# A change to a kernel

A Trainium2 kernel in raw Bass. Each change is traced through the code before it is run; then its result is given, and at the end why.

## The inputs

From the reference program:

~~~python
D_MODEL = 1024
BATCH = 1
SEQ = 256
DEPTH = 4
DEC_BATCH = 1
DEC_SEQ = 64
PAST_LEN = 128
CHUNK = 64
N_MIXERS = 3
N_A = (DEPTH + 2) // 3
N_B = (DEPTH + 1) // 3
N_C = DEPTH // 3
NORM_EPS = 1e-6
ROPE_THETA = 500000.0
Q_BLOCK = 128
A_HEADS = 16
A_HEAD_DIM = 64
A_KV_HEADS = 2
A_ROT = A_HEAD_DIM // 4
IDX_HEADS = 8
IDX_DIM = 64
IDX_ROT = IDX_DIM // 4
TOPK_MAX = 256
A_O_Q = A_HEADS * A_HEAD_DIM
A_O_K = A_O_Q + A_KV_HEADS * A_HEAD_DIM
A_O_V = A_O_K + A_KV_HEADS * A_HEAD_DIM
A_O_QI = A_O_V + IDX_HEADS * IDX_DIM
A_O_KI = A_O_QI + IDX_DIM
A_IN = A_O_KI + IDX_HEADS
B_HEAD_DIM = 64
B_HEADS = D_MODEL // B_HEAD_DIM
B_DECAY_LORA = 64
B_ICL_LORA = 64
B_GATE_LORA = 128
B_GN_EPS = 64e-5
C_HEADS = 16
C_NOPE = 64
C_ROPE = 32
C_V = 64
C_Q_RANK = 512
C_KV_RANK = 256
C_IN = C_Q_RANK + C_KV_RANK + C_ROPE
D_FF = 2816
CONV_W = 3
kernel_name = 'hybrid_dsa_rwkv7_mla_convffn_step'
F32 = jnp.float32
~~~

The reference program's inputs, by name, type and shape:

~~~text
x_prompt: float32 [1, 256, 1024]
x_sample: float32 [1, 64, 1024]
cache_a_k: float32 [2, 1, 128, 2, 64]
cache_a_v: float32 [2, 1, 128, 2, 64]
cache_a_idx: float32 [2, 1, 128, 64]
state_b_wkv: float32 [1, 1, 16, 64, 64]
state_b_shift: float32 [1, 1, 1024]
cache_c_latent: float32 [1, 1, 128, 256]
cache_c_rope: float32 [1, 1, 128, 32]
state_ffn_conv: float32 [4, 1, 2, 5632]
n_mix: float32 [4, 1024]
n_ffn: float32 [4, 1024]
n_final: float32 [1024]
a_w_in: float32 [2, 1024, 1864]
a_w_out: float32 [2, 1024, 1024]
b_mu: float32 [1, 6, 1024]
b_w_rkv: float32 [1, 3, 1024, 1024]
b_w0: float32 [1, 1024]
b_w1: float32 [1, 1024, 64]
b_w2: float32 [1, 64, 1024]
b_a0: float32 [1, 1024]
b_a1: float32 [1, 1024, 64]
b_a2: float32 [1, 64, 1024]
b_g1: float32 [1, 1024, 128]
b_g2: float32 [1, 128, 1024]
b_k_k: float32 [1, 1024]
b_k_a: float32 [1, 1024]
b_r_k: float32 [1, 16, 64]
b_ln_w: float32 [1, 1024]
b_ln_b: float32 [1, 1024]
b_w_out: float32 [1, 1024, 1024]
c_w_in: float32 [1, 1024, 800]
c_g_q: float32 [1, 512]
c_g_kv: float32 [1, 256]
c_w_uq: float32 [1, 512, 1536]
c_w_ukv: float32 [1, 256, 2048]
c_w_out: float32 [1, 1024, 1024]
f_w_up: float32 [4, 1024, 5632]
f_w_conv: float32 [4, 3, 5632]
f_b_conv: float32 [4, 5632]
f_w_down: float32 [4, 2816, 1024]
~~~

## The kernel

This version passes the check below. Parts that the changes do not touch are left out, as marked.

~~~python
from contextlib import ExitStack
import numpy as np
import concourse.bass as bass
from concourse import mybir
F32 = mybir.dt.float32
F32R = mybir.dt.float32r
ALU = mybir.AluOpType
ACT = mybir.ActivationFunctionType
AX = mybir.AxisListType
D, KD = 1024, 8
SEQ, DEC, PAST = 256, 64, 128
T = DEC + SEQ
KEYS = PAST + T
DEPTH, DFF = 4, 2816
# ... lines 15 to 18 left out
SLOT = 2304
# ... lines 20 to 22 left out
DECAY = -float(np.exp(np.float32(-0.5)))
# ... lines 24 to 26 left out
VOFF, _n = {}, 0
for _name, _rows in VECS:
    VOFF[_name] = _n
    _n += _rows
NVEC = _n
VGROUPS = -(-NVEC // 128)
# ... lines 33 to 39 stand in the diff
    _n += _w
NCONST = _n
def constants():
    c = np.zeros((128, NCONST), np.float32)
    def put(name, a):
        o, w = COFF[name]
        c[:a.shape[0], o:o + w] = a
    put("ident", np.eye(128))
    put("ones", np.ones((128, 128)))
    h = np.arange(128) // 64
# ... lines 50 to 87 left out
    in1 = np.arange(256)[None, :] < (((q + 128) // 64 + 1) * 64)[:, None]
    put("valid0", np.where(in0, 0.0, INVALID))
    put("valid1", np.where(in1, 0.0, INVALID))
    put("off0", np.where(in0, 0.0, OFF))
    put("off1", np.where(in1, 0.0, OFF))
    same = h[:, None] == h[None, :]
    r, s = np.arange(128)[:, None], np.arange(128)[None, :]
    sub = (r // 16) == (s // 16)
    put("m_diag", (same & sub & (s < r)).astype(np.float32))
    put("m_off", (same & ~sub & (s < r)).astype(np.float32))
# ... lines 98 to 103 stand in the diff
    put("eps", np.broadcast_to(np.array([EPS, 64e-5, 0.0], np.float32), (128, 3)))
    return c
class Slab:
    def __init__(self, kind, idx, kt, w, loads, chunks):
        self.kind, self.idx, self.kt, self.w, self.loads, self.chunks = kind, idx, kt, w, loads, chunks
        self.layer = None
def vec_rows(ap):
    names = "abcdef"[:len(ap.shape)]
    flat = ap if len(ap.shape) == 1 else ap.rearrange(f"{' '.join(names)} -> ({' '.join(names)})")
# ... lines 113 to 115 left out
def build(nc, i_, o_):
# ... lines 117 to 119 left out
    def cols(w, c0, n, k0=0, kt=None):
        kt = kt or w.shape[0] // 128
# ... lines 122 to 176 left out
    with ExitStack() as ctx:
        base = [-(-nc.sbuf_base // 64) * 64]
        def at(name, shape, dt, offset):
            return nc.alloc_sbuf_tensor_at(name, shape, dt, offset=offset)
        def size(shape):
            b = 4
            for x in shape[1:]:
                b *= x
            return -(-b // 64) * 64
        def sb(name, shape, dt=F32):
# ... lines 187 to 189 left out
        def sem(name):
# ... lines 191 to 193 left out
        V = sb("V", [128, VGROUPS * 128])
        raw_at = base[0]
# ... lines 196 to 198 left out
        x_at = base[0]
# ... lines 200 to 209 left out
        over = base[0]
# ... lines 211 to 219 left out
        def C(name, rows=128):
            o, w = COFF[name]
            return con[0:rows, o:o + w]
# ... lines 223 to 238 left out
        QT = take("QT", [128, 2, 2, T])
# ... lines 240 to 243 left out
        PT = take("PT", [128, 1024])
# ... lines 245 to 250 left out
        KT = take("KT", [128, 2, KEYS])
# ... lines 252 to 261 left out
        WI = take("WI", [128, 3, 8])
# ... lines 263 to 279 left out
        LATH, LATL = (t[:, 4 * T:4 * T + 2 * KEYS].rearrange("p (k n) -> p k n", k=2) for t in (XHf, XLf))
        take = region(over)
        HN = take("HN", [128, KD, T])
        XX = take("XX", [128, KD, T])
        MX = take("MX", [128, KD, T])
        R = take("R", [128, KD, T])
        K = take("K", [128, KD, T])
        VV = take("VV", [128, KD, T])
        LW = take("LW", [128, KD, T])
        A = take("A", [128, KD, T])
        G = take("G", [128, KD, T])
        LT = take("LT", [128, T])
        LTg = at("LTg", [128, T], F32, rms_at)
        Dend = take("Dend", [128, KD, 5])
        onemka = take("onemka", [128, KD])
        sho = take("sho", [128, 16])
        shot = take("shot", [16, 128])
        x_take = region(x_at)
        L1 = x_take("L1", [128, KD, 256])
        L2 = x_take("L2", [128, 2, D])
        SS = [at(f"SS{g}", [128, 4, 128], F32, a_) for g, a_ in enumerate((sq_at, rms_at))]
# ... lines 301 to 312 stand in the diff
            sem, "w_hi w_lo mm_done con_in vec_in x_in cache_in stored".split())
        (vt_ready, v_copied, xt_ready, x_done, sq_done, ssq_done, ms_done, rms_done, xn_done) = map(
            sem, "vt_ready v_copied xt_ready x_done sq_done ssq_done ms_done rms_done xn_done".split())
        (u_evac, c2_done, hist_done, ust_done, ffn_step, silu_done, g_done, ust_turned, ust_copied) = map(
            sem, "u_evac c2_done hist_done ust_done ffn_step silu_done g_done ust_turned ust_copied".split())
        (tile_evac, perm_done, cos_done, rope_done, turned, turned_in, rows_out, dots_done, relu_done, score_done,
         mask_done, mask_copied) = map(sem, ("tile_evac perm_done cos_done rope_done turned turned_in rows_out dots_done "
                                             "relu_done score_done mask_done mask_copied").split())
        (qk_done, max_done, exp_done, rsum_done, prob_done, pt_turned, pt_act, pt_dve, pv_done, oh_done, ol_done) = map(
            sem, "qk_done max_done exp_done rsum_done prob_done pt_turned pt_act pt_dve pv_done oh_done ol_done".split())
        rows_turned = sem("rows_turned")
        (dve_c, act_c, pool_c, pads_set, y_turned, y_copied) = map(
            sem, "dve_c act_c pool_c pads_set y_turned y_copied".split())
# ... lines 326 to 356 left out
        for layer in range(DEPTH):
            GAIN[norm_of[layer, "mix"]] = ("n_mix", layer)
            GAIN[norm_of[layer, "ffn"]] = ("n_ffn", layer)
        GAIN[norm_final] = ("n_final", 0)
        TILES = ((0, 64), (64, 128), (192, 128))
        (mix_done, rkv_evac, lora_in, lora_mid, lora_act, lora_out, lora_evac, shift_set, shift_turned, shift_out) = map(
# ... lines 363 to 386 stand in the diff
            if "d" in e_:
                d_ += 1
                DVE_AT[z_] = d_
# ... lines 390 to 399 stand in the diff
        block = ctx.enter_context(nc.Block())
        @block.sync
        def _(sp):
            sp.dma_start(con[:, :], i_["const"]).then_inc(con_in, 16)
            xs, xp = i_["x_sample"][0], i_["x_prompt"][0]
            sp.dma_start(xin[0:64, 0, :], xs).then_inc(x_in, 16)
            sp.dma_start(xin[:, 1, :], xp[0:128]).then_inc(x_in, 16)
            sp.dma_start(xin[:, 2, :], xp[128:256]).then_inc(x_in, 16)
            def load(n, f=None, i=None):
                s = slabs[n]
                for dst, src in s.loads:
                    sp.dma_start(raw[n % 2][:, 0:s.kt * s.w].rearrange("p (k w) -> p k w", w=s.w)[:, :, dst:dst + src.shape[2]],
                                 src).then_inc(w_raw[n % 2], 16)
# ... lines 413 to 417 left out
            while n < N:
# ... lines 419 to 421 left out
                if s.kind == "up":
                    layer = s.layer
                    w = i_["f_w_up"][layer]
                    with sp.Fori(0, NF // 2) as i:
                        for j in range(2):
                            wait_free(i * 2 + (n + j))
                            dst = raw[(n + j) % 2][:, 0:2048].rearrange("p (k w) -> p k w", w=256)
                            for h in range(2):
                                src = w[:, bass.ds((i * 2 + j) * 128 + h * DFF, 128)].rearrange("(k p) n -> p k n", p=128)
# ... lines 431 to 440 left out
        r_, e_, q_, w_ = 0, 0, 0, 0
# ... lines 442 to 453 left out
        def _(pool):
            chain = Chain(pool, pool_c)
# ... lines 456 to 493 left out
            def ffn(layer):
                F0 = NF * layer
                st = V[:, VOFF["state_ffn_conv"] + layer * 88:VOFF["state_ffn_conv"] + layer * 88 + 88].rearrange(
# ... lines 497 to 518 left out
            def pool_rwkv(layer):
                s0 = first_slab[layer, "mix"]
                pool.wait_ge(mm_done, done_after[s0 + 11])
                for dst, src in ((L1[:, :, 0:64], i_["b_w1"][0].rearrange("(k p) n -> p k n", p=128)),
# ... lines 523 to 525 left out
                    pool.dma_start(dst, src).then_inc(lora_in, 16)
# ... lines 527 to 530 left out
                flat = LW[:, :, :].rearrange("p k n -> p (k n)")
                pool.tensor_scalar(flat, flat, DECAY, None, ALU.mult).then_inc(lw_done, 1)
                pool.wait_ge(lora_evac, 24)
                for g in range(2):
                    ins = pool.memset(SS[g][:, :, :], 0.0)
                chain(ins)
                for g in range(2):
                    for e in range(2):
                        src = i_["state_b_wkv"][0, 0].rearrange("(g q e) i j -> g e i q j", g=2, e=2)[g, e]
# ... lines 540 to 564 stand in the diff
                                    store(dst, stg[64 * e:64 * e + 64, :, 64 * e:64 * e + 64])
                                else:
                                    pool.dma_start(dst, stg[64 * e:64 * e + 64, :, 64 * e:64 * e + 64]).then_inc(state_stored, 16)
            def pool_mla(layer):
                E, Rb, Q = E0[layer], R0[layer], Q0[layer]
                pool.wait_ge(x_done, 8 * xs_of[norm_of[layer, "mix"]] + 8)
                chain(pool.memset(cr[:, :], 0.0))
# ... lines 572 to 593 left out
            for layer in range(DEPTH):
                mixer, inst = layer % 3, layer // 3
                if mixer == 0:
# ... lines 597 to 605 left out
                    for z, (c, n_) in enumerate(TILES):
                        pool.wait_ge(rows_out, ROWS_BEFORE[layer] + z + 1)
                        if z == 0:
                            dst = [o_[q][inst, 0] for q in ("a_k_sample", "a_v_sample", "a_idx_sample")]
                        else:
                            dst = [o_[q][inst, 0, 128 * (z - 1):128 * z] for q in ("a_k_prompt", "a_v_prompt", "a_idx_prompt")]
# ... lines 612 to 643 left out
        def _(pe):
            ident, ones = C("ident"), C("ones")
# ... lines 646 to 650 left out
            def product(out, n, c0, xh, xl, m=128, start=True, stop=True, before=None):
                wh, wl = parts(n)
                kt = slabs[n].kt
# ... lines 654 to 663 left out
            def turn(out, in_):
                n_ = in_.shape[0]
                return pe.transpose(out, in_, ident[0:n_, 0:n_])
# ... lines 667 to 684 left out
            def qk(q, qt, kt_of, kdim):
                if q:
                    pe.wait_ge(max_done, q)
                for e in range(2):
                    Q_, K_ = qt(e), kt_of(e)
# ... lines 690 to 769 left out
            def dsa(layer):
# ... lines 771 to 809 left out
                for h in range(8):
                    if h >= 2:
                        pe.wait_ge(relu_done, 8 * inst + h - 1)
                    r_ = slice(64 * (h % 2), 64 * (h % 2) + 64)
# ... lines 814 to 838 left out
            def pe_rwkv(layer, _):
# ... lines 840 to 851 left out
                for a in range(3):
                    r_ = (slice(0, 64), slice(64, 128), slice(0, 128))[a]
                    c_ = (slice(0, 64), slice(64, 128), slice(128, 256))[a]
                    pe.wait_ge(mix_done, 4 + a)
                    for k in range(KD):
                        last = pe.matmul(psum[4 + a][r_, 0:T], L1[:, k, c_], MX[:, k, :], start=(k == 0), stop=(k == KD - 1))
# ... lines 858 to 865 left out
                def head_sums(src, base_, wait, free):
                    for k in range(KD):
                        wait(k)
                        free(k)
                        pe.matmul(psum[k % 4][:, 0:T], C("headsum"), src[:, k, :], start=True, stop=True).then_inc(hs_done, 1)
# ... lines 871 to 873 left out
                head_sums(XX, 8, lambda k: pe.wait_ge(bonus_in, k + 1), lambda k: k < 4 or pe.wait_ge(bonus_out, k - 3))
                pe.wait_ge(state_in, 64)
                pe.wait_ge(rec_ready, 1)
                for g in range(2):
                    for q in range(4):
                        last = turn(psum[4 * g][:, 128 * q:128 * q + 128], SS[g][:, q, :])
# ... lines 880 to 949 stand in the diff
                pe.wait_ge(y_mean, 8)
                head_sums(MX, 24, lambda k: pe.wait_ge(y_sq, k + 1), lambda k: k < 4 or pe.wait_ge(y_root, k - 3))
                pe.wait_ge(y_root, 8)
                mixer_out(layer, lambda k: XH[:, k, :], lambda k: XL[:, k, :], lambda: pe.wait_ge(y_parts, 8))
            def pe_mla(layer, _):
                s0, jn = first_slab[layer, "mix"], norm_of[layer, "mix"]
# ... lines 956 to 984 left out
                for j in range(2):
# ... lines 986 to 988 left out
                    for st, c in enumerate((0, 128, 192, 320)):
                        e_ = 7 + 12 * j + st
                        pe.wait_ge(tile_evac, E + e_ - 1)
                        b = psum[0 if e_ % 2 == 0 else 2]
                        for k in range(2):
# ... lines 994 to 996 left out
                            last = pe.matmul(b[:, 0:512], LATL[:, k, c:c + 128], vh, start=False, stop=(k == 1))
                        last.then_inc(mm_done, 1)
                    for h in range(8):
                        e_ = 11 + 12 * j + h
# ... lines 1001 to 1055 left out
        def _(act):
# ... lines 1057 to 1178 left out
            def dsa(layer):
# ... lines 1180 to 1183 left out
                def evac(t):
# ... lines 1185 to 1187 left out
                    if t == 2:
                        dst = WIf[:, :]
                    elif t == 4:
                        dst = VTf[:, :]
                    else:
# ... lines 1193 to 1196 left out
                        dst = qraw[:, r % 2, :]
# ... lines 1198 to 1224 left out
            def act_rwkv(layer, _):
# ... lines 1226 to 1234 left out
                for a in range(3):
                    r_ = (slice(0, 64), slice(64, 128), slice(0, 128))[a]
# ... lines 1237 to 1239 left out
                    for m in range(KD):
                        act.wait_ge(lora_out, 8 * a + m + 1)
                        ps = psum[(8 * a + m) % 4][:, 0:T]
                        if a < 2:
                            act.activation((LW, A)[a][:, m, :], ps, ACT.Sigmoid, bias=vcol(("b_w0", "b_a0")[a], m)).then_inc(lora_evac, 1)
                        else:
                            act.copy(G[:, m, :], ps).then_inc(lora_evac, 1)
                act.wait_ge(cc_done, 1)
                act.activation(T1[:, :, :], HN[:, :, :], ACT.Exp)
                act.activation(T2[:, :, :], HN[:, :, :], ACT.Exp, scale=-1.0).then_inc(decay_done, 1)
                act.wait_ge(lwp_done, 1)
                act.activation(LW[:, :, :], LW[:, :, :], ACT.Exp).then_inc(prev_done, 1)
                act.wait_ge(kk_raw, 1)
                act.activation(XX[:, :, :], MX[:, :, :], ACT.Square).then_inc(kk_sq, 1)
                for k in range(KD):
                    act.wait_ge(hs_done, k + 1)
# ... lines 1256 to 1281 stand in the diff
                for k in range(KD):
                    act.wait_ge(y_mean, k + 1)
                    act.activation(MX[:, k, :], R[:, k, :], ACT.Square).then_inc(y_sq, 1)
                for k in range(KD):
                    act.wait_ge(hs_done, 24 + k + 1)
                    act.activation(MX[:, k, :], psum[k % 4][:, 0:T], ACT.Sqrt, bias=C("eps")[:, 1:2], scale=1.0 / 64).then_inc(y_root, 1)
                mixer_out(layer)
            def act_mla(layer, _):
# ... lines 1290 to 1293 left out
                def evac(e_, dst, rows, cols_, b):
                    act.wait_ge(mm_done, done + e_ + 1)
                    act.copy(dst, psum[b][0:rows, 0:cols_]).then_inc(tile_evac, 1)
# ... lines 1297 to 1312 left out
                for j in range(2):
                    split_hi(s0 + 4 + j)
                    for st in range(4):
                        e_ = 7 + 12 * j + st
                        evac(e_, VC[:, st, 512 * j:512 * j + 512], 128, 512, 0 if e_ % 2 == 0 else 2)
                    for h in range(8):
                        e_ = 11 + 12 * j + h
# ... lines 1320 to 1351 left out
        def _(dve):
            chain = Chain(dve, dve_c)
            def split_lo(n, count=None):
                s_ = slabs[n]
                dve.wait_ge(w_hi, n + 1 if count is None else count)
                w_ = s_.kt * s_.w
# ... lines 1358 to 1525 left out
            def over_pairs(name, n_=4):
                m_ = C(name)
                return m_.rearrange("p (o n) -> p o n", o=1).to_broadcast([128, n_, m_.shape[1]])
            def dve_rwkv(layer, _):
# ... lines 1530 to 1566 left out
                    ins = dve.tensor_tensor_scan(HN[:, k, :], C("scan_keep"), LW[:, k, :], 0.0, ALU.mult, ALU.add)
# ... lines 1568 to 1586 left out
                for k in range(KD):
                    dve.wait_ge(hs_done, 8 + k + 1)
                    dve.tensor_tensor(XX[:, k, :], psum[k % 4][:, 0:T], VV[:, k, :], ALU.mult).then_inc(bonus_out, 1)
                dve.wait_ge(decay_done, 1)
                dve.tensor_copy(Dend[:, :, :], T1[:, :, 63:T:64])
                dve.tensor_tensor(A[:, :, :], A[:, :, :], T2[:, :, :], ALU.mult)
                dve.tensor_tensor(K[:, :, :], K[:, :, :], T2[:, :, :], ALU.mult)
                dve.tensor_tensor(R[:, :, :], R[:, :, :], T1[:, :, :], ALU.mult)
                dve.wait_ge(prev_done, 1)
                f_ = [t[:, :, :].rearrange("p k n -> p (k n)") for t in (MX, LW)]
# ... lines 1597 to 1647 stand in the diff
                for k in range(KD):
                    dve.wait_ge(hs_done, 16 + k + 1)
                    dve.scalar_tensor_tensor(out=R[:, k, :], in0=psum[k % 4][:, 0:T], scalar=-1.0 / 64, in1=R[:, k, :],
                                             op0=ALU.mult, op1=ALU.add).then_inc(y_mean, 1)
                dve.wait_ge(y_mean, 8)
                dve.wait_ge(z_staged, 4)
                for k in range(KD):
                    dve.wait_ge(y_root, k + 1)
                    chain(dve.reciprocal(MX[:, k, :], MX[:, k, :]))
                    chain(dve.tensor_tensor(R[:, k, :], R[:, k, :], MX[:, k, :], ALU.mult))
# ... lines 1658 to 1661 left out
                    dve.tensor_tensor(XL[:, k, :], MX[:, k, :], XH[:, k, :].bitcast(F32), ALU.subtract).then_inc(y_parts, 1)
# ... lines 1663 to 1739 left out
    arrays, ins, outs = {}, {}, {}
# ... lines 1741 to 1743 left out
        ins[name] = nc.dram_tensor(f"in_{name}", a.shape, F32, kind="ExternalInput").ap()
    arrays["in_const"] = constants()
    ins["const"] = nc.dram_tensor("in_const", arrays["in_const"].shape, F32, kind="ExternalInput").ap()
    for name, shape in _OUTS:
# ... lines 1748 to 1751 left out
~~~

## The check

Each version is built for the chip and then run in the instruction-level simulator with its race detector on. The run must end, and the outputs must be finite and agree with the reference within bounds. A version can fail by a data race, a semaphore race, a deadlock, NaN or inf, wrong values, a read of memory that it has not written, or a refusal by the build. The simulator fills memory that was never written with NaN and refuses most reads of bytes that still belong to an earlier tile. The race detector takes semaphore waits and drains, with what follows from them, as order. Queue order serves between TensorE's matmuls and transposes, except in the row-tile case below; on another engine it does not order a compute instruction's write after an earlier compute instruction's read, whatever the distance. It also counts as data races, when nothing orders them, two engines on one PSUM bank and 32-partition quadrant, reads included; two matmuls from different row tiles of one tiling mode into one bank and quadrant; and two Pool instructions in which different Q7 cores both read or both write the same 16 partitions, the cores being counted from each operand's start partition. A wait on an engine's compute instruction covers its earlier compute instructions. Most reads of SBUF or PSUM bytes last written under another tensor's name are refused, padding included.

## Change 1, to the kernel above

~~~diff
--- before.py
+++ after.py
@@ -33,7 +33,8 @@
 CONSTS = [("ident", 128), ("ones", 128), ("headsum", 128), ("perm_a", 128), ("perm_c", 96), ("place", 96),
           ("place_rot", 96), ("cos_a", T), ("sin_a", T), ("cos_c", T), ("sin_c", T), ("valid0", 128),
           ("valid1", 256), ("off0", 128), ("off1", 256), ("m_diag", 128), ("mt_diag", 128), ("m_off", 128),
-          ("mt_strict", 128), ("mt_incl", 64), ("scan_keep", T), ("zero", 192), ("eps", 3)]
+          ("mt_strict", 128), ("mt_incl", 64), ("diag16", 128), ("diag16_st", 64), ("m_off_st", 64),
+          ("ident64_st", 64), ("ident16_st", 16), ("scan_keep", T), ("zero", 192), ("eps", 3)]
 COFF, _n = {}, 0
 for _name, _w in CONSTS:
     COFF[_name] = (_n, _w)
@@ -98,6 +99,12 @@
     put("mt_diag", (same & sub & (r < s)).astype(np.float32))
     put("mt_strict", (same & (r < s)).astype(np.float32))
     put("mt_incl", ((r % 64) <= np.arange(64)[None, :]).astype(np.float32))
+    st, c64 = (np.arange(128) % 64)[:, None], np.arange(64)[None, :]
+    put("diag16", (same & sub).astype(np.float32))
+    put("diag16_st", ((st // 16) == (c64 // 16)).astype(np.float32))
+    put("m_off_st", (((st // 16) != (c64 // 16)) & (c64 < st)).astype(np.float32))
+    put("ident64_st", (st == c64).astype(np.float32))
+    put("ident16_st", ((st % 16) == np.arange(16)[None, :]).astype(np.float32))
     keep = np.ones((128, T), np.float32)
     keep[:, ::CHUNK] = 0.0
     put("scan_keep", keep)
@@ -301,12 +308,23 @@
         x_take = region(x_at)
         T1 = x_take("T1", [128, KD, T])
         T2 = x_take("T2", [128, KD, T])
-        BDAT = {}
-        slots_ = []
-        for nm, a0, cnt in (("HN", over, 5), ("LW", over + 6 * size([128, KD, T]), 5), ("T1", x_at, 5), ("T2", x_at + size([128, KD, T]), 5)):
-            slots_ += [a0 + 2048 * z for z in range(cnt)]
-        BD = [[at(f"bd{g}_{z}", [128, 4, 128], F32, slots_[g * 10 + z]) for z in range(10)] for g in range(2)]
-        BX = [[at(f"bx{g}_{z}", [128, 4, 128], F32, raw_at + 2048 * (g * 4 + z)) for z in range(4)] for g in range(2)]
+        slots = [a0 + 2048 * z for a0, cnt in ((over, 5), (over + 6 * size([128, KD, T]), 5), (x_at, 5), (x_at + size([128, KD, T]), 5))
+                 for z in range(cnt)] + [raw_at + 2048 * z for z in range(8)]
+        BD_SLOTS = (("A",), ("B", "M2", "M8", "Q2"), ("K", "M2T"), ("V", "DT"), ("MT", "M4T", "QT", "UB"), ("M", "M4"), ("MO",),
+                    ("NT",), ("AR",), ("H",), ("VB",), ("BT",), ("KT",), ("ZB",))
+        ST_SLOTS = (("MOs", "RS"), ("DTs", "XS"), ("QI", "US"), ("QS",), ("VS",), ("ZS",))
+        S16 = ("MS", "MTS", "M2s", "M2Ts", "M4s", "P1", "P2", "P4", "P8")
+        BD, ST = [{}, {}], [{}, {}]
+        for g in range(2):
+            for z, names in enumerate(BD_SLOTS):
+                t_ = at(f"bd{g}_{z}", [128, 4, 128], F32, slots[14 * g + z])
+                BD[g].update({n_: t_ for n_ in names})
+            a0 = raw_at + (2 + g) * size([128, SLOT])
+            for z, names in enumerate(ST_SLOTS):
+                t_ = at(f"st{g}_{z}", [128, 4, 64], F32, a0 + 1024 * z)
+                ST[g].update({n_: t_ for n_ in names})
+            for z, n_ in enumerate(S16):
+                ST[g][n_] = at(f"s16{g}_{n_}", [128, 4, 16], F32, a0 + 1024 * len(ST_SLOTS) + 256 * z)
         psum = [ctx.enter_context(nc.psum_tensor(f"bank{b}", [128, 512], F32)) for b in range(8)]
         w_raw = [sem("w_raw0"), sem("w_raw1")]
         (w_hi, w_lo, mm_done, con_in, vec_in, x_in, cache_in, stored) = map(
@@ -363,24 +381,37 @@
             sem, "mix_done rkv_evac lora_in lora_mid lora_act lora_out lora_evac shift_set shift_turned shift_out".split())
         (lw_done, cc_done, decay_done, lwp_done, prev_done, kk_raw, kk_sq, hs_done, hs_root, bonus_in, bonus_out, rec_ready) = map(
             sem, "lw_done cc_done decay_done lwp_done prev_done kk_raw kk_sq hs_done hs_root bonus_in bonus_out rec_ready".split())
-        (built_pool, built_dve, state_in, state_turned, state_set, z_turned, z_staged, rec_done, y_mean, y_sq, y_root, y_parts) = map(
-            sem, "built_pool built_dve state_in state_turned state_set z_turned z_staged rec_done y_mean y_sq y_root y_parts".split())
+        (built_pool, state_in, state_turned, state_set, z_turned, z_staged, rec_done, y_mean, y_sq, y_root, y_parts) = map(
+            sem, "built_pool state_in state_turned state_set z_turned z_staged rec_done y_mean y_sq y_root y_parts".split())
         state_stored = sem("state_stored")
         (placed, cqn_done, lat_parts, mla_turned, mla_cached, kc_rope, latf_done) = map(
             sem, "placed cqn_done lat_parts mla_turned mla_cached kc_rope latf_done".split())
         stage_pe = [sem("stage_pe0"), sem("stage_pe1")]
         stage_act = [sem("stage_act0"), sem("stage_act1")]
         stage_dve = [sem("stage_dve0"), sem("stage_dve1")]
-        STAGES = [("mT", "d", ()), ("m", "d", ()), ("nT", "d", ()), ("arT", "d", ()),
-                  ("vt", "a", (0,)), ("bt", "a", (1,)), ("kt", "a", (2,)),
-                  ("m2", "a", (0, 1, 3)), ("m2T", "a", (0, 1, 4)), ("p2", "d", (7, 0, 5)),
-                  ("m4", "a", (7, 8, 6)), ("m4T", "a", (7, 8)), ("p4", "d", (10, 9, 8)),
-                  ("m8", "a", (10, 11, 9)), ("p8", "d", (13, 12, 10)), ("qT", "ad", (14, 1, 11)),
-                  ("q", "a", (14, 1, 12)), ("q2", "a", (15, 16, 13)), ("h", "d", (17, 15, 14)),
-                  ("rhs", "a", (4, 2, 15)), ("x1", "a", (19, 14, 16)), ("u", "a", (20, 18, 17)),
-                  ("y", "a", (21, 3, 18)), ("z", "d", (21, 6, 5, 19))]
+        STAGES = [("mT", "d", (), (("B", "@a"),)), ("m", "d", (), (("A", "@b"),)),
+                  ("ms", "a", ("mT",), (("MT", "%ident16_st"),)), ("mTs", "ad", ("m",), (("M", "%ident16_st"),)),
+                  ("nT", "d", (), (("K", "@a"),)),
+                  ("m2", "ad", ("mT", "ms"), (("MT", "MS"),)), ("m2T", "ad", ("m", "mTs"), (("M", "MTS"),)),
+                  ("arT", "d", (), ()),
+                  ("p2", "d", ("m2", "mTs"), (("M2", "P1"),)),
+                  ("m4", "ad", ("m2", "m2T"), (("M2T", "M2s"),)), ("m4T", "d", ("m2", "m2T"), (("M2", "M2Ts"),)),
+                  ("vt", "a", (), ()),
+                  ("p4", "d", ("m4", "p2"), (("M4", "P2"),)), ("m8", "d", ("m4", "m4T"), (("M4T", "M4s"),)),
+                  ("vs", "a", (), (("V", "%ident64_st"),)),
+                  ("p8", "d", ("m8", "p4"), (("M8", "P4"),)),
+                  ("bt", "a", (), ()), ("qT", "ad", ("p8", "m"), (("MO", "DTs"),)),
+                  ("q", "a", ("p8", "m"), (("DT", "MOs"),)), ("kt", "a", (), ()),
+                  ("q2", "a", ("qT", "q"), (("QT", "QS"),)),
+                  ("rhs", "a", ("nT", "vs"), (("A", "ZS"), ("NT", "VS"))),
+                  ("h", "d", ("q2", "qT"), (("Q2", "QI"),)),
+                  ("x1", "a", ("rhs", "p8"), (("DT", "RS"),)), ("u", "a", ("x1", "h"), (("H", "XS"),)),
+                  ("y", "a", ("u", "arT", "vt"), ()), ("z", "d", ("u", "bt", "kt"), (("BT", "US"), ("KT", "VS")))]
+        AT = {st[0]: z_ for z_, st in enumerate(STAGES)}
+        SIDE = 16
+        WIDTH = {st[0]: 16 if st[0] in ("ms", "mTs", "m2", "m2T", "p2", "m4", "m4T", "p4", "m8", "p8") else 64 for st in STAGES}
         ACT_AT, DVE_AT, a_, d_ = {}, {}, 0, 0
-        for z_, (_, e_, _) in enumerate(STAGES):
+        for z_, (_, e_, _, _) in enumerate(STAGES):
             if "a" in e_:
                 a_ += 1
                 ACT_AT[z_] = a_
@@ -390,10 +421,13 @@
         ACT_STAGES, DVE_STAGES = a_, d_
         CHUNKS = 5
         def taken(eng, g, c, z):
+            z = AT[z] if isinstance(z, str) else z
             if z in ACT_AT:
                 eng.wait_ge(stage_act[g], c * ACT_STAGES + ACT_AT[z])
             if z in DVE_AT:
                 eng.wait_ge(stage_dve[g], c * DVE_STAGES + DVE_AT[z])
+        def pieces(t):
+            return [(t[64 * e:64 * e + 64, :, 64 * e:64 * e + 64], slice(64 * e, 64 * e + 64)) for e in range(2)]
         vec_loads = [0]
         STORES_AT = {}
         n_cache = 4 * 2
@@ -540,25 +574,29 @@
                         pool.dma_start(SS[g][64 * e:64 * e + 64, :, 64 * e:64 * e + 64], src).then_inc(state_in, 16)
                 pool.wait_ge(rec_ready, 1)
                 for g in range(2):
-                    for z in range(4):
-                        ins = pool.memset(BD[g][z][:, :, :], 0.0)
+                    for name in ("A", "B", "K", "V", "MT", "H"):
+                        ins = pool.memset(BD[g][name][:, :, :], 0.0)
                 ins.then_inc(built_pool, 1)
                 pool.wait_ge(built_pool, 1)
                 for c in range(CHUNKS):
                     for g in range(2):
+                        for name, src, last in (("K", K, "m4"), ("A", MX, "rhs"), ("B", A, "h")):
+                            if c:
+                                taken(pool, g, c - 1, last)
+                            for dst, r_ in pieces(BD[g][name]):
+                                ins = pool.tensor_copy(dst, src[r_, 4 * g:4 * g + 4, 64 * c:64 * c + 64])
+                        ins.then_inc(built_pool, 1)
+                    for g in range(2):
                         if c:
-                            taken(pool, g, c - 1, 19)
-                            taken(pool, g, c - 1, 20)
-                        for z, src in ((0, MX), (3, VV)):
-                            for e in range(2):
-                                r_ = slice(64 * e, 64 * e + 64)
-                                ins = pool.tensor_copy(BD[g][z][r_, :, r_], src[r_, 4 * g:4 * g + 4, 64 * c:64 * c + 64])
+                            taken(pool, g, c - 1, "x1")
+                        for dst, r_ in pieces(BD[g]["V"]):
+                            ins = pool.tensor_copy(dst, VV[r_, 4 * g:4 * g + 4, 64 * c:64 * c + 64])
                         ins.then_inc(built_pool, 1)
                     if c in (0, CHUNKS - 1):
                         for g in range(2):
                             pool.wait_ge(z_staged, 2 * (c > 0) + g + 1)
                             name = "b_wkv_prompt" if c else "b_wkv_sample"
-                            stg = (BD[0][4 + g] if c else SS[g])
+                            stg = (BD[0][("MT", "M")[g]] if c else SS[g])
                             for e in range(2):
                                 dst = o_[name][0, 0].rearrange("(g q e) i j -> g e i q j", g=2, e=2)[g, e]
                                 if c:
@@ -880,70 +918,62 @@
                     last.then_inc(state_turned, 1)
                 def recurrence(c):
                     cols_ = slice(64 * c, 64 * c + 64)
-                    for z, (name, _, needs) in enumerate(STAGES):
+                    for z, (name, _, needs, terms) in enumerate(STAGES):
                         for g in range(2):
-                            b = BD[g]
-                            vt, bt, kt, Z = BX[g]
+                            b, s_ = BD[g], ST[g]
                             bank = psum[4 * g + z % 4]
                             if z == 0:
-                                pe.wait_ge(built_pool, 2 * c + g + 2)
-                                pe.wait_ge(built_dve, 2 * c + g + 1)
+                                pe.wait_ge(built_pool, 4 * c + g + 2)
                                 if c == 0:
                                     pe.wait_ge(state_set, g + 1)
                                 if c == 1:
                                     pe.wait_ge(z_staged, g + 1)
-                            if z < 4 and c:
-                                taken(pe, g, c - 1, 20 + z)
+                            if name == "vt":
+                                pe.wait_ge(built_pool, 4 * c + g + 4)
+                            if z >= 4:
+                                taken(pe, g, c, z - 4)
+                            elif c:
+                                taken(pe, g, c - 1, max(w for w in range(len(STAGES)) if w % 4 == z))
                             if name == "rhs":
                                 pe.wait_ge(state_set, 2 * (c > 0) + g + 1)
                                 if c:
-                                    taken(pe, g, c - 1, 23)
+                                    taken(pe, g, c - 1, "z")
                             for q_ in needs:
                                 taken(pe, g, c, q_)
-                            def mm(lhs, rhs, n_=128, start=True, stop=True, o=0):
-                                for q in range(4):
-                                    r = rhs(q) if callable(rhs) else rhs[:, q, :]
-                                    x = pe.matmul(bank[:, o + n_ * q:o + n_ * q + n_], lhs[:, q, :], r, start=start, stop=stop,
-                                                  skip_group_check=True)
-                                return x
-                            if name == "arT":
-                                mm(b[1], lambda q: R[:, 4 * g + q, cols_], 64)
-                                last = mm(b[2], lambda q: R[:, 4 * g + q, cols_], 64, o=256)
-                            elif name in ("vt", "bt", "kt"):
-                                src = b[{"vt": 3, "bt": 1, "kt": 2}[name]]
-                                for q in range(4):
-                                    last = turn(bank[:, 128 * q:128 * q + 128], src[:, q, :])
-                            elif name in ("rhs", "z", "y"):
-                                for q in range(4):
-                                    if name == "rhs":
-                                        terms = ((b[0][:, q, :], Z[:, q, :]), (b[7][:, q, :], vt[:, q, :]))
-                                    elif name == "z":
-                                        terms = ((bt[:, q, :], b[1][:, q, :]), (kt[:, q, :], vt[:, q, :]))
+                            n_ = WIDTH[name]
+                            for q in range(4):
+                                if name == "arT":
+                                    for w, l_ in enumerate("BK"):
+                                        last = pe.matmul(bank[:, 256 * w + 64 * q:256 * w + 64 * q + 64], b[l_][:, q, :],
+                                                         R[:, 4 * g + q, cols_], start=True, stop=True, skip_group_check=True)
+                                elif name in ("vt", "bt", "kt"):
+                                    last = turn(bank[:, 128 * q:128 * q + 128], b[name[0].upper()][:, q, :])
+                                else:
+                                    if name == "y":
+                                        ar = b["AR"][:, :, :].rearrange("p a (b n) -> p (a b) n", n=64)
+                                        ops = ((b["ZB"][:, q, :], R[:, 4 * g + q, cols_]), (b["UB"][:, q, :], ar[:, q, :]),
+                                               (b["VB"][:, q, :], ar[:, 4 + q, :]))
                                     else:
-                                        ar = b[8][:, :, :].rearrange("p a (b n) -> p (a b) n", n=64)
-                                        terms = ((Z[:, q, :], R[:, 4 * g + q, cols_]), (b[1][:, q, :], ar[:, q, :]),
-                                                 (vt[:, q, :], ar[:, 4 + q, :]))
-                                    n_ = 64 if name == "y" else 128
-                                    for w, (l_, r_) in enumerate(terms):
+                                        ops = [(b[l_][:, q, :], C(r_[1:]) if r_[0] == "%" else
+                                                {"@a": MX, "@b": A}[r_][:, 4 * g + q, cols_] if r_[0] == "@" else s_[r_][:, q, :])
+                                               for l_, r_ in terms]
+                                    for w, (l_, r_) in enumerate(ops):
                                         last = pe.matmul(bank[:, n_ * q:n_ * q + n_], l_, r_, start=(w == 0),
-                                                         stop=(w == len(terms) - 1), skip_group_check=True)
-                            else:
-                                l_, r_ = {"mT": (1, 0), "m": (0, 1), "nT": (2, 0), "m2": (4, 5), "m2T": (5, 4), "p2": (1, 9),
-                                          "m4": (2, 1), "m4T": (1, 2), "p4": (5, 3), "m8": (4, 5), "p8": (1, 9), "qT": (6, 3),
-                                          "q": (3, 6), "q2": (4, 5), "h": (1, 2), "x1": (3, 4), "u": (9, 5)}[name]
-                                last = mm(b[l_], b[r_])
+                                                         stop=(w == len(ops) - 1), skip_group_check=True)
                             last.then_inc(stage_pe[g], 1)
                 for c in range(CHUNKS):
                     recurrence(c)
                     if c in (0, CHUNKS - 1):
                         for g in range(2):
-                            taken(pe, g, c, 23)
-                            taken(pe, g, c, 20)
+                            taken(pe, g, c, "z")
+                            for w in range(len(STAGES) - 4, len(STAGES)):
+                                if w % 4 == 0:
+                                    taken(pe, g, c, w)
                             for q in range(4):
-                                last = turn(psum[4 * g][:, 128 * q:128 * q + 128], BX[g][3][:, q, :])
+                                last = turn(psum[4 * g][:, 128 * q:128 * q + 128], BD[g]["ZB"][:, q, :])
                             last.then_inc(z_turned, 1)
                 for g in range(2):
-                    for z in (20, 21, 22, 23):
+                    for z in range(len(STAGES) - 4, len(STAGES)):
                         taken(pe, g, CHUNKS - 1, z)
                 pe.wait_ge(z_staged, 4)
                 head_sums(R, 16, lambda k: None, lambda k: k < 4 or pe.wait_ge(y_mean, k - 3))
@@ -1256,26 +1286,38 @@
                     act.activation(XX[:, k, :], psum[k % 4][:, 0:T], ACT.Sqrt).then_inc(hs_root, 1)
                 for g in range(2):
                     act.wait_ge(state_turned, g + 1)
-                    act.copy(BX[g][3][:, :, :], psum[4 * g][:, :].rearrange("p (q n) -> p q n", q=4)).then_inc(state_set, 1)
+                    bank = psum[4 * g][:, :].rearrange("p (q n) -> p q n", q=4)
+                    act.copy(BD[g]["ZB"][:, :, :], bank)
+                    for e in range(2):
+                        r_ = slice(64 * e, 64 * e + 64)
+                        ins = act.copy(ST[g]["ZS"][r_, :, :], bank[r_, :, r_])
+                    ins.then_inc(state_set, 1)
                 for c in range(CHUNKS):
-                    for z, (name, e_, _) in enumerate(STAGES):
+                    for z, (name, e_, _, _) in enumerate(STAGES):
                         if "a" not in e_:
                             continue
                         for g in range(2):
                             act.wait_ge(stage_pe[g], len(STAGES) * c + z + 1)
-                            bank = psum[4 * g + z % 4]
-                            dst = {"vt": BX[g][0], "bt": BX[g][1], "kt": BX[g][2], "m2": BD[g][1], "m2T": BD[g][2], "m4": BD[g][5],
-                                   "m4T": BD[g][4], "m8": BD[g][1], "qT": BD[g][4], "q": BD[g][5], "q2": BD[g][1],
-                                   "rhs": BD[g][4], "x1": BD[g][5], "u": BD[g][1]}.get(name)
+                            n_ = 128 if name in ("vt", "bt", "kt") else WIDTH[name]
+                            bank = psum[4 * g + z % 4][:, 0:4 * n_].rearrange("p (q n) -> p q n", q=4)
+                            full = {"vt": "VB", "bt": "BT", "kt": "KT"}
+                            stacked = {"ms": "MS", "mTs": "MTS", "m2": "M2s", "m2T": "M2Ts", "m4": "M4s", "vs": "VS", "q": "QS",
+                                       "rhs": "RS", "x1": "XS", "u": "US"}
+                            diag = {"qT": "QT", "q2": "Q2", "u": "UB"}
                             if name == "y":
-                                act.copy(R[:, 4 * g:4 * g + 4, 64 * c:64 * c + 64],
-                                         bank[:, 0:256].rearrange("p (q n) -> p q n", q=4)).then_inc(stage_act[g], 1)
-                            else:
-                                act.copy(dst[:, :, :], bank[:, :].rearrange("p (q n) -> p q n", q=4)).then_inc(stage_act[g], 1)
+                                ins = act.copy(R[:, 4 * g:4 * g + 4, 64 * c:64 * c + 64], bank)
+                            if name in full:
+                                ins = act.copy(BD[g][full[name]][:, :, :], bank)
+                            if name in stacked:
+                                ins = act.copy(ST[g][stacked[name]][:, :, :], bank)
+                            if name in diag:
+                                for dst, r_ in pieces(BD[g][diag[name]]):
+                                    ins = act.copy(dst, bank[r_, :, :])
+                            ins.then_inc(stage_act[g], 1)
                     if c in (0, CHUNKS - 1):
                         for g in range(2):
                             act.wait_ge(z_turned, 2 * (c > 0) + g + 1)
-                            act.copy((BD[0][4 + g] if c else SS[g])[:, :, :], psum[4 * g][:, :].rearrange("p (q n) -> p q n", q=4)
+                            act.copy((BD[0][("MT", "M")[g]] if c else SS[g])[:, :, :], psum[4 * g][:, :].rearrange("p (q n) -> p q n", q=4)
                                      ).then_inc(z_staged, 1)
                 split_hi(first_slab[layer, "out"])
                 act.wait_ge(state_stored, 64)
@@ -1597,51 +1639,66 @@
                 dve.scalar_tensor_tensor(out=f_[0], in0=f_[0], scalar=-1.0, in1=f_[1], op0=ALU.mult, op1=ALU.mult).then_inc(rec_ready, 1)
                 dve.wait_ge(rec_ready, 1)
                 dve.wait_ge(built_pool, 1)
+                def spread(dst, bank, mask, n_):
+                    w_ = dst.shape[2]
+                    shape = [128, 4, w_ // n_, n_]
+                    m_ = C(mask).rearrange("p (u o n) -> p u o n", u=1, n=n_).to_broadcast(shape)
+                    return dve.tensor_tensor(dst[:, :, :].rearrange("p q (o n) -> p q o n", n=n_),
+                                             bank.rearrange("p q (o n) -> p q o n", o=1).to_broadcast(shape), m_, ALU.mult)
                 for c in range(CHUNKS):
-                    for g in range(2):
-                        if c:
-                            taken(dve, g, c - 1, 22)
-                            taken(dve, g, c - 1, 23)
-                        for z, src in ((1, A), (2, K)):
-                            for e in range(2):
-                                r_ = slice(64 * e, 64 * e + 64)
-                                ins = dve.tensor_copy(BD[g][z][r_, :, r_], src[r_, 4 * g:4 * g + 4, 64 * c:64 * c + 64])
-                        ins.then_inc(built_dve, 1)
-                    for z, (name, e_, _) in enumerate(STAGES):
+                    for z, (name, e_, _, _) in enumerate(STAGES):
                         if "d" not in e_:
                             continue
                         for g in range(2):
                             dve.wait_ge(stage_pe[g], len(STAGES) * c + z + 1)
-                            b = BD[g]
-                            bank = psum[4 * g + z % 4][:, :].rearrange("p (q n) -> p q n", q=4)
+                            b, s_ = BD[g], ST[g]
+                            n_ = WIDTH[name]
+                            bank = psum[4 * g + z % 4][:, 0:4 * n_].rearrange("p (q n) -> p q n", q=4)
+                            if "a" in e_:
+                                dve.wait_ge(stage_act[g], c * ACT_STAGES + ACT_AT[z])
                             if name == "mT":
-                                chain(dve.tensor_tensor(b[4][:, :, :], bank, over_pairs("mt_diag"), ALU.mult))
-                                ins = dve.tensor_tensor(b[9][:, :, :], b[4][:, :, :], over_pairs("ident"), ALU.add)
+                                ins = spread(b["MT"], bank, "mt_diag", 64)
                             elif name == "m":
-                                dve.tensor_tensor(b[5][:, :, :], bank, over_pairs("m_diag"), ALU.mult)
-                                ins = dve.tensor_tensor(b[6][:, :, :], bank, over_pairs("m_off"), ALU.mult)
+                                spread(b["M"], bank, "m_diag", 64)
+                                spread(b["MO"], bank, "m_off", 64)
+                                ins = dve.tensor_tensor(s_["MOs"][:, :, :], bank, over_pairs("m_off_st"), ALU.mult)
                             elif name == "nT":
-                                ins = dve.tensor_tensor(b[7][:, :, :], bank, over_pairs("mt_strict"), ALU.mult)
+                                ins = spread(b["NT"], bank, "mt_strict", 64)
                             elif name == "arT":
-                                ins = dve.tensor_tensor(b[8][:, :, :].rearrange("p a (b n) -> p (a b) n", n=64),
+                                ins = dve.tensor_tensor(b["AR"][:, :, :].rearrange("p a (b n) -> p (a b) n", n=64),
                                                         psum[4 * g + z % 4][:, :].rearrange("p (q n) -> p q n", q=8),
                                                         over_pairs("mt_incl", 8), ALU.mult)
-                            elif name in ("p2", "p4", "p8", "h"):
-                                old, new = {"p2": (9, 3), "p4": (3, 9), "p8": (9, 3), "h": (2, 9)}[name]
-                                ins = dve.tensor_tensor(b[new][:, :, :], bank, b[old][:, :, :], ALU.add)
+                            elif name == "mTs":
+                                ins = dve.tensor_tensor(s_["P1"][:, :, :], s_["MTS"][:, :, :], over_pairs("ident16_st"), ALU.add)
+                            elif name in ("m2", "m2T", "m4", "m4T", "m8"):
+                                src = s_[name.upper() + "s"][:, :, :] if "a" in e_ else bank
+                                ins = spread(b[name.upper()], src, "diag16", 16)
+                            elif name in ("p2", "p4"):
+                                old = {"p2": "P1", "p4": "P2"}[name]
+                                ins = dve.tensor_tensor(s_[name.upper()][:, :, :], bank, s_[old][:, :, :], ALU.add)
+                            elif name == "p8":
+                                chain(dve.tensor_tensor(s_["P8"][:, :, :], bank, s_["P4"][:, :, :], ALU.add))
+                                spread(s_["DTs"], s_["P8"][:, :, :], "diag16_st", 16)
+                                ins = spread(b["DT"], s_["P8"][:, :, :], "diag16", 16)
                             elif name == "qT":
-                                dve.wait_ge(stage_act[g], c * ACT_STAGES + ACT_AT[z])
-                                ins = dve.tensor_tensor(b[2][:, :, :], b[4][:, :, :], over_pairs("ident"), ALU.add)
+                                ins = dve.tensor_tensor(s_["QI"][:, :, :], bank, over_pairs("ident64_st"), ALU.add)
+                            elif name == "h":
+                                for dst, r_ in pieces(b["H"]):
+                                    ins = dve.tensor_tensor(dst, bank[r_, :, :], s_["QI"][r_, :, :], ALU.add)
                             else:
-                                Z = BX[g][3]
-                                chain(dve.tensor_tensor(Z[:, :, :], bank, Z[:, :, :], ALU.add))
-                                for q in range(4):
-                                    ins = dve.tensor_scalar(Z[:, q, :], Z[:, q, :], Dend[:, 4 * g + q, c:c + 1], None, ALU.mult)
+                                chain(dve.tensor_tensor(s_["ZS"][:, :, :], bank, s_["ZS"][:, :, :], ALU.add))
+                                end = Dend[:, 4 * g:4 * g + 4, c:c + 1]
+                                for dst, r_ in pieces(b["ZB"]):
+                                    dve.tensor_tensor(dst, s_["ZS"][r_, :, :], end[r_].to_broadcast([64, 4, 64]), ALU.mult)
+                                chain(dve.tensor_tensor(s_["ZS"][:, :, :], s_["ZS"][:, :, :], end.to_broadcast([128, 4, 64]), ALU.mult))
+                                dve.sem_inc(stage_dve[g], 1)
+                                continue
                             ins.then_inc(stage_dve[g], 1)
                     if c == 0:
                         for g in range(2):
                             dve.wait_ge(z_turned, g + 1)
-                            dve.memset(BX[g][3][:, :, :], 0.0).then_inc(state_set, 1)
+                            dve.memset(ST[g]["ZS"][:, :, :], 0.0)
+                            dve.memset(BD[g]["ZB"][:, :, :], 0.0).then_inc(state_set, 1)
                 dve.wait_ge(z_turned, 4)
                 dve.sem_inc(rec_done, 1)
                 split_lo(first_slab[layer, "out"])
~~~

### Trace

1. Hunks in order.
- CONSTS and constants(): `mt_diag` and the rest stay. Five masks are added (128+64+64+64+16 = 336 columns, 1344 bytes per partition).
- Slots: 28 blocks of 2048 bytes, made of 20 in HN/LW/T1/T2 and 8 in raw. `BD_SLOTS` has 14 name groups per g. `ST_SLOTS` and `S16` are placed at `raw_at + (2 + g) * size([128, SLOT])`.
- Semaphores: `built_dve` is dropped.
- STAGES: now 27 entries, each with a needs list and a terms list. `SIDE`, `AT`, `WIDTH`, `taken` by name and `pieces` are new.
- Pool: builds K, A, B and then V per chunk, on `built_pool`.
- PE: a new recurrence on banks `4 * g + z % 4`, with a new tail.
- Act: ZB/ZS set-up, plus stacked and diagonal evacuations.
- DVE: `spread`, new evacuations, and a new Z update.

2. Slots and bytes. HN is 8*320*4 = 10240 bytes, which is five blocks of 2048. The list has 20+8 = 28 entries, and 14 per g uses all of them. Group g=1, z=6..13 falls in raw: 8*2048 = 16384 bytes, below 2*9216 = 18432. One ST area takes 6*1024 + 9*256 = 8448 bytes, below 9216. What lies at raw_at + 18432 is declared in left-out lines. The 1344 bytes of constants are small, and the total cannot be formed from the print.

3. Can the build refuse a new view? `spread` views a mask as (u=1, o, n). For `MT`, w_ = 128 and n_ = 64, so o = 2 and the shape is [128, 4, 2, 64]. For `M2`, n_ = 16 gives [128, 4, 8, 16]. For `DTs`, it gives [128, 4, 4, 16] with a 64-column mask. The element counts agree. Each DVE operation has one PSUM tensor input at most, and Pool touches SBUF only. Output widths are at most 512 fp32, one bank. Nothing here looks refusable.

4. Counts on `built_pool`. The memsets give 1. Chunk 0 gives 2 and 3 (K/A/B for g=0,1), then 4 and 5 (V). PE waits `4 * c + g + 2` at z=0, which is 2 or 3, and `4 * c + g + 4` at vt, which is 4 or 5. At chunk 2 the values are 10/11 and 12/13, and at chunk 4 they are 18/19 and 20/21. They match, and `built_dve` has no remaining wait in the printed code.

5. Stage numbers: mT0 m1 ms2 mTs3 nT4 m2 5, m2T6, arT7, p2 8, m4 9, m4T10, vt11, p4 12, m8 13, vs14, p8 15, bt16, qT17, q18, kt19, q2 20, rhs21, h22, x1 23, u24, y25, z26. For bank reuse, PE does `if z >= 4: taken(pe, g, c, z - 4)`. Stages 0..3 of a new chunk wait for the old 24, 25, 26 and 23, the last users of banks 0..3. Both evacuators are waited for. In the "ad" stages DVE waits on `stage_act` before touching the bank, so Act and DVE do not meet there. Bank use is ordered.

6. Is the zero background kept? QT and UB are written by `pieces` into the slot that held M4T. M4T came from `spread(..., "diag16", 16)`, which writes all 128 columns with zeros across heads. Q2 follows M8 in the same way. H was cleared by Pool, and ZB got a full copy at the start. No unwritten bytes show up.

7. Now slot sharing. `("B", "M2", "M8", "Q2")` is one tensor, since `BD[g].update({n_: t_ for n_ in names})` gives all four names the same `t_`. `("K", "M2T")` is another. When is B last needed as B? PE reads it at mT (0), at arT (7) through `for w, l_ in enumerate("BK")`, and at bt (16) through `b[name[0].upper()]`. K is read at nT (4), arT (7) and kt (19).

8. When does M2 land? In chunk 0, g=0, DVE at m2 does `dve.wait_ge(stage_pe[g], len(STAGES) * c + z + 1)`, value 6. It also waits `stage_act` for Act's M2s copy. Then `spread(b[name.upper()], src, "diag16", 16)` writes the B slot. stage_pe = 6 covers PE only through stage 5, so arT need not have run.

9. Does PE wait the other way before arT? Its needs are `()`, and its z-4 wait is for stage 3 (mTs). Stage 6 needs m and mTs, plus stage 2 as bank wait. Stage 5 needs mT and ms, plus stage 1. None of these reaches the DVE or Act count for m2. PE's read of `b["B"]` at stage 7 and DVE's write of the same bytes are therefore ordered in neither direction. Likewise, DVE's M2T write after stage_pe = 7 meets the arT read of `b["K"]`. Separate queues give no order without a semaphore. The architecture page of the Trainium skill says engines synchronize only through semaphores and that unsynced access to one memory is a real hazard. This is a data race already in chunk 0.

10. Even if that race resolved kindly, bt at stage 16 transposes the slot after `M8` was written by stage 13's evacuation: p8 needs m8, and qT comes later still. BT would be M8 transposed instead of B. kt at 19 would transpose M2T. These feed `z`, whose terms are `("BT", "US"), ("KT", "VS")`, so the state would be numerically wrong.

11. Pool's refill: for c=2, `("K", K, "m4")` waits only for stage 9 of chunk 1, while kt of chunk 1 reads that slot at 19. That is a further unordered pair. At c=1 the `z_staged` wait of chunk 0 hides it.

12. Is there a deadlock before this? The first chunk needs rec_ready, built_pool 2 and state_set 1. All of them come from work that does not depend on the recurrence. vt waits for V, which Pool builds without waiting at c=0. Execution reaches arT.

13. Weighing: the unordered DVE M2/M2T writes against PE's arT reads come first, in chunk 0, and are missing from the order on every schedule. The wrong BT/KT values would show only at the final comparison. The expected failure is a data race report on the B/M2 or K/M2T slot.

Verdict before the run: it fails with a data race (chance of passing: 3 in 100).

### Result

The version failed with a data race.

~~~text
RaceCondition: Single-core race (core 0)
READ(bd0_1_134) without proper synchronization with prior op WRITE(bd0_1_134) which is DVE instruction #647, but this READ is only synchronized with DVE instructions through #644.
Prior Instruction I-13954 : DVE TensorTensor wait:S[stage_act0]>=3 out=[dt.float32@bd0_1_134_set:[[512, 128], [1, 512]]] in=[dt.float32@s160_M2s_155_set:[[64, 128], [16, 4], [0, 8], [1, 16]], dt.float32@con_50_set+3424:[[4275, 128], [0, 4], [1, 128]]] op=AluOpType.mult  update:S[stage_dve0]++1
Current Instruction I-4266 :  PE Matmult wait:S[stage_dve0]>=3 out=[dt.float32@bank3_set:[[512, 128], [1, 64]]] in=[dt.float32@R_115_set:[[2560, 128], [1, 64]], dt.float32@bd0_1_134_set:[[512, 128], [1, 128]]] start_tensor_calc=True stop_tensor_calc=True tile_size=(128, 128) tile_position=(0, 0) 
~~~

## Trying a fix

Steps 7 to 10 found it: bd0_1 holds B and M2, DVE #647 is the m2 spread after stage_act0>=3, and the bank3 Matmult is arT, synchronized only through #644. Moving arT, bt and kt before m2 orders every B and K read. Step 11's K refill is mended too.

~~~diff
--- before.py
+++ after.py
@@ -393,6 +393,6 @@
                   ("ms", "a", ("mT",), (("MT", "%ident16_st"),)), ("mTs", "ad", ("m",), (("M", "%ident16_st"),)),
                   ("nT", "d", (), (("K", "@a"),)),
+                  ("arT", "d", (), ()), ("bt", "a", (), ()), ("kt", "a", (), ()),
                   ("m2", "ad", ("mT", "ms"), (("MT", "MS"),)), ("m2T", "ad", ("m", "mTs"), (("M", "MTS"),)),
-                  ("arT", "d", (), ()),
                   ("p2", "d", ("m2", "mTs"), (("M2", "P1"),)),
                   ("m4", "ad", ("m2", "m2T"), (("M2T", "M2s"),)), ("m4T", "d", ("m2", "m2T"), (("M2", "M2Ts"),)),
@@ -401,6 +401,6 @@
                   ("vs", "a", (), (("V", "%ident64_st"),)),
                   ("p8", "d", ("m8", "p4"), (("M8", "P4"),)),
-                  ("bt", "a", (), ()), ("qT", "ad", ("p8", "m"), (("MO", "DTs"),)),
-                  ("q", "a", ("p8", "m"), (("DT", "MOs"),)), ("kt", "a", (), ()),
+                  ("qT", "ad", ("p8", "m"), (("MO", "DTs"),)),
+                  ("q", "a", ("p8", "m"), (("DT", "MOs"),)),
                   ("q2", "a", ("qT", "q"), (("QT", "QS"),)),
                   ("rhs", "a", ("nT", "vs"), (("A", "ZS"), ("NT", "VS"))),
@@ -1690,5 +1690,5 @@
                                 end = Dend[:, 4 * g:4 * g + 4, c:c + 1]
                                 for dst, r_ in pieces(b["ZB"]):
-                                    dve.tensor_tensor(dst, s_["ZS"][r_, :, :], end[r_].to_broadcast([64, 4, 64]), ALU.mult)
+                                    chain(dve.tensor_tensor(dst, s_["ZS"][r_, :, :], end[r_].to_broadcast([64, 4, 64]), ALU.mult))
                                 chain(dve.tensor_tensor(s_["ZS"][:, :, :], s_["ZS"][:, :, :], end.to_broadcast([128, 4, 64]), ALU.mult))
                                 dve.sem_inc(stage_dve[g], 1)
~~~

With arT 5, bt 6, kt 7, m2 8 and m2T 9, the DVE waits on stage_pe cover all reads of B and K, and the K refill after m4 covers kt. Counts and banks follow STAGES. The ZB products read ZS just before DVE rewrites it, a second unordered pair, so they are chained. The main risk is the ST area at raw_at + 18432, whose other users stand in left-out lines. Chance of passing: 77 in 100.

The patched version passed the check.

The run confirms the patched version as a whole; it was not run on a chip. The reorder cures the fault and keeps the shared slots. It gives up the placement of `arT`, `bt` and `kt` among the later steps: they now stand ahead of `m2` in the PE queue. The added `chain` was not tested alone. Its wait on the first ZB product is more than needed, since the second would cover both. The forecast's ST area rested on left-out lines.

## Why change 1 failed

The rule is in the check: when one engine writes bytes that another engine reads or writes, semaphore waits or drains, with what follows from them, must order the two, and names that share one tensor share its bytes. Before the change `arT`, `vt`, `bt` and `kt` stood ahead of `m2` in STAGES, so the evacuator's wait on `stage_pe` for `m2` covered them.

A chip would be harmed: PE could take M2 for B. The architecture page of the Trainium skill calls unsynced access to one memory a real hazard.

The trace in hindsight. The verdict was right, and by the real cause. Steps 8 and 9 decided it.

The M2T/K pair, the wrong BT and KT of step 10 and the early refill of step 11 are not in the message (not run); the patched version has none of them. The trace missed one place: in `z`, DVE read `ZS` into `ZB` and then rewrote `ZS` in place with no wait between, which by the check's rule is likely a race too. The patched version waits between the two. What lies behind raw in step 2 rested on left-out lines.

To carry over. When several names are given one buffer, list every stage that reads the old name, including reads built from strings such as `enumerate("BK")`, and check that the new name's first write is ordered after the last of them. Check the same for the refill of the old name against the last read of either name.
